# A change to a kernel

A Trainium2 kernel in Tile. Each change is traced through the code before it is run; then its result is given, and at the end why.

## The inputs

From the reference program:

~~~python
D_MODEL = 1024
BATCH = 1
SEQ = 256
DEPTH = 2
N_A_LAYERS = DEPTH // 2
N_B_LAYERS = DEPTH - N_A_LAYERS
HEAD_DIM = 64
SB_HEADS = D_MODEL // HEAD_DIM
SWA_Q_HEADS = D_MODEL // HEAD_DIM
SWA_KV_HEADS = 4
SWA_GROUP = SWA_Q_HEADS // SWA_KV_HEADS
WINDOW = 128
Q_BLOCK = 128
D_FF = 2816
ROPE_THETA = 10000.0
RMS_EPS = 1e-6
FFN_RES_SCALE = 0.5
kernel_name = "yoco_stickbreak_swa_sink_macaron"
_drawn_inputs = setup_inputs
def setup_inputs(seed: int = 0) -> dict:
    key = jax.random.key(seed)
    ks = jax.random.split(key, 20)
    f32 = jnp.float32
    def w(k, shape, fan_in):
        return jax.random.normal(k, shape, f32) * (fan_in ** -0.5)
    def gain(k, shape):
        return 1.0 + 0.02 * jax.random.normal(k, shape, f32)
    return {
        "x": jax.random.normal(ks[0], (BATCH, SEQ, D_MODEL), f32),
        "ffn1_norm": gain(ks[1], (DEPTH, D_MODEL)),
        "ffn1_w_in": w(ks[2], (DEPTH, D_MODEL, 2 * D_FF), D_MODEL),
        "ffn1_w_out": w(ks[3], (DEPTH, D_FF, D_MODEL), D_FF),
        "mix_norm": gain(ks[4], (DEPTH, D_MODEL)),
        "ffn2_norm": gain(ks[5], (DEPTH, D_MODEL)),
        "ffn2_w_in": w(ks[6], (DEPTH, D_MODEL, 2 * D_FF), D_MODEL),
        "ffn2_w_out": w(ks[7], (DEPTH, D_FF, D_MODEL), D_FF),
        "sb_w_qkv": w(ks[8], (N_A_LAYERS, D_MODEL, 3 * SB_HEADS * HEAD_DIM), D_MODEL),
        "sb_w_o": w(ks[9], (N_A_LAYERS, SB_HEADS * HEAD_DIM, D_MODEL), SB_HEADS * HEAD_DIM),
        "kv_norm": gain(ks[10], (D_MODEL,)),
        "kv_w": w(ks[11], (D_MODEL, 2 * SWA_KV_HEADS * HEAD_DIM), D_MODEL),
        "swa_w_q": w(ks[12], (N_B_LAYERS, D_MODEL, SWA_Q_HEADS * HEAD_DIM), D_MODEL),
        "swa_sinks": 0.5 * jax.random.normal(ks[13], (N_B_LAYERS, SWA_Q_HEADS), f32),
        "swa_w_o": w(ks[14], (N_B_LAYERS, SWA_Q_HEADS * HEAD_DIM, D_MODEL), SWA_Q_HEADS * HEAD_DIM),
        "final_norm": gain(ks[15], (D_MODEL,)),
    }
def setup_inputs(seed=0):
    import zlib
    import numpy as np
    out = dict(_drawn_inputs(seed))
    spreads = {}
    factors = {'ffn1_norm': 4.679,
     'mix_norm': 4.036,
     'ffn2_norm': 5.643,
     'kv_norm': 8.0,
     'swa_sinks': 31.089,
     'final_norm': 8.177}
    for name, (base, spread) in spreads.items():
        noise = np.random.default_rng([zlib.crc32(name.encode()), seed]).standard_normal(out[name].shape)
        drawn = base * np.exp(spread * noise) if base else spread * noise
        out[name] = __import__('jax').numpy.asarray(drawn.astype(out[name].dtype))
    for name, factor in factors.items():
        out[name] = (out[name] * factor).astype(out[name].dtype)
    return out
~~~

## The kernel

This version passes the check below. Parts that the changes do not touch are left out, as marked.

~~~python
from contextlib import ExitStack
import concourse.bass as bass
import concourse.tile as tile
from concourse import bass_utils, mybir
from concourse.masks import make_identity
from concourse._compat import with_exitstack
F32 = mybir.dt.float32
F32R = mybir.dt.float32r
BF16 = mybir.dt.bfloat16
AF = mybir.ActivationFunctionType
ALU = mybir.AluOpType
AX = mybir.AxisListType
P = 128
D = 1024
KD = D // P
NT = 2
S = NT * P
DFF = 2816
KF = DFF // P
HD = 64
H = 16
# ... lines 22 to 42 stand in the diff
    tc: tile.TileContext,
    x, ffn1_norm, ffn1_w_in, ffn1_w_out, mix_norm, ffn2_norm, ffn2_w_in, ffn2_w_out,
    sb_w_qkv, sb_w_o, kv_norm, kv_w, swa_w_q, swa_sinks, swa_w_o, final_norm,
    rope, out,
):
    nc = tc.nc
    PE, ACT, DVE, POOL = nc.tensor, nc.scalar, nc.vector, nc.gpsimd
# ... lines 50 to 52 left out
    const = sb("const", 1)
    hpool = sb("hpool", 1)
    npool = sb("npool", 2)
    xtp = sb("xtp", 1)
    rawp = sb("rawp", RAWS)
    pairp = sb("pairp", PAIRS)
    kvp = sb("kvp", 1)
    psum = sb("psum", 3, space=bass.MemoryType.PSUM)
    def bank(name):
        return psum.tile([P, 512], F32, name=name, tag="bank", bufs=6)
    def tp(name):
        return psum.tile([P, 512], F32, name=name, tag="tp", bufs=2)
    class Weave:
        def __init__(self):
            self.time, self.chains, self.inside, self.critical = 0.0, [], False, 0
# ... lines 68 to 74 left out
        def step(self, c):
# ... lines 76 to 81 left out
        def start(self, gen):
            c = [self.time, gen]
            self.chains.append(c)
            self.step(c)
            return c
        def wait_for(self, cond):
            while not cond():
                c = min(self.chains, key=lambda c: c[0])
                self.time = max(self.time, c[0])
                self.step(c)
                if not self.inside:
                    stream.pump()
        def wait(self, *cs):
            self.wait_for(lambda: not any(c in self.chains for c in cs))
        def until(self, *cs):
            while any(c in self.chains for c in cs):
                yield 200
    class Stream:
        def __init__(self):
            self.plan, self.tiles = [], []
            self.loads, self.taken, self.free = 0, 0, [0.0] * PAIRS
            self.work, self.next, self.hold = None, 0.0, False
        def add(self, src, a, b, uses):
            self.plan.append((src, a, b, uses))
        def load(self, most=1000):
            while self.loads < most and self.loads < len(self.plan) and self.loads < len(self.tiles) + RAWS - (self.work is not None):
                src, a, b, uses = self.plan[self.loads]
# ... lines 109 to 117 stand in the diff
            raw, a, b, uses = self.plan[n]
            hi = pairp.tile([P, a, b], F32R, name="w_hi", tag="hi")
            lo = pairp.tile([P, a, b], F32R, name="w_lo", tag="lo")
            self.tiles.append([hi, lo, uses])
            if raw is None:
# ... lines 123 to 128 stand in the diff
                    eng.tensor_sub(out=l_[:, prev], in0=r[:, prev], in1=h_[:, prev].bitcast(F32))
                if i < a * b:
                    prev = slice(i, i + PIECE)
                    ACT.copy(out=h_[:, prev], in_=r[:, prev])
                    yield
        def piece(self, now=True):
            if self.work is None:
                if not self.free or len(self.tiles) == len(self.plan) or (not now and self.free[0] > weave.time):
                    return False
                self.free.pop(0)
                self.load()
                self.work = self.split(len(self.tiles))
            try:
                next(self.work)
            except StopIteration:
                self.work = None
                self.load()
            return True
# ... lines 147 to 150 left out
        def take(self):
            n = self.taken
            self.taken += 1
            while len(self.tiles) <= n or (len(self.tiles) == n + 1 and self.work is not None):
                assert self.piece(), "no room for the next weight tile"
            return self.tiles[n]
        def used(self, tile_):
            tile_[2] -= 1
            if tile_[2] == 0:
                self.free.append(weave.time + Y_FREE)
    weave, stream = Weave(), Stream()
    held = []
    def mm(ps, lhsT, rhs, start, stop):
# ... lines 164 to 177 stand in the diff
    POOL.tensor_copy(out=identb, in_=ident)
    mhalf = const.tile([P, 1], F32, name="mhalf")
    POOL.memset(mhalf, -0.5)
    def triangle(name, base, sign, value, dt):
        f = const.tile([P, P], F32, name=name + "_f", tag="tri_f", bufs=2)
        POOL.memset(f, 0.0)
        POOL.affine_select(out=f, in_=f, compare_op=ALU.is_ge, fill=value, base=base,
                           pattern=[[-sign, P]], channel_multiplier=sign)
        m = const.tile([P, P], dt, name=name)
        POOL.tensor_copy(out=m, in_=f)
# ... lines 188 to 191 left out
    for i, (base, sign) in enumerate(((-1, -1), (0, 1))):
        POOL.affine_select(out=mask_win[:, i * P:(i + 1) * P], in_=mask_win[:, i * P:(i + 1) * P],
                           compare_op=ALU.is_ge, fill=NEG, base=base, pattern=[[-sign, P]],
                           channel_multiplier=sign)
    ntri = triangle("ntri", -1, -1, -1.0, F32R)
    onesf = const.tile([P, P], F32, name="onesf", tag="tri_f", bufs=2)
    POOL.memset(onesf, -1.0)
    nones = const.tile([P, P], F32R, name="nones")
# ... lines 200 to 225 stand in the diff
    def transposes(ps, srcs):
        for i, src in enumerate(srcs):
            PE.transpose(out=ps[:, i * P:(i + 1) * P], in_=src, identity=ident)
# ... lines 229 to 242 stand in the diff
            mm(ps, *pair, first and i == 0, last and i == 2)
        stream.used(w)
        cols(ps.shape[-1], 3)
    def new_xT(pool, name):
        return (pool.tile([P, KD, S], F32R, name=name + "_h", bufs=1),
                pool.tile([P, KD, S], F32R, name=name + "_l", bufs=1))
# ... lines 249 to 285 stand in the diff
        plan512(wv, 2 * D)
        for g in range(4):
            if g == 3:
                plan512(wv, 2 * D + 512)
            plan256(wv, 256 * g)
            plan256(wv, D + 256 * g)
        plan_out(sb_w_o[0])
        plan_ffn(ffn2_w_in[0], ffn2_w_out[0])
        stream.add(None, KD, S, 2 * KD)
        plan_ffn(ffn1_w_in[1], ffn1_w_out[1], lambda: plan512(by_k(kv_w), 0))
# ... lines 296 to 335 stand in the diff
                for j in range(2):
                    for k in ks[-2:]:
                        mms(t, k, (j,))
                    done[t].append(j)
# ... lines 340 to 387 stand in the diff
            vs = v(i)
            mm(ops[rs, i * S:(i + 1) * S], vs[0], w[:, i * S:(i + 1) * S], i == 0, False)
            mm(ops[rs, i * S + P:(i + 1) * S], vs[1], w[:, 512 + i * P:512 + (i + 1) * P], False, i == 1)
            cols(384, 4)
    def two(ap):
# ... lines 393 to 409 stand in the diff
            n = 2 * g + par
            if n >= 2:
                yield from weave.until(chains[n - 2])
            rs = slice(par * HD, (par + 1) * HD)
            z0, z1 = bank("z0"), bank("z1")
            held.append(n)
            for i in range(2):
                mm(z0[:, i * S:(i + 1) * S], kT[rs, i, 0:P], qT[rs, i, :], i == 0, False)
            for i in range(2):
                mm(z1[:, i * P:(i + 1) * P], kT[rs, i, P:S], qT[rs, i, P:S], i == 0, False)
            mm(two(z0)[:, :, 0:P], identb, twice(mask_sb), False, False)
            mm(two(z1[:, 0:S]), identb, twice(mask_sb), False, True)
            cols(768, 4)
# ... lines 423 to 434 left out
            sh = pool.tile([P, 768], F32R, name="sp_h")
            sl = pool.tile([P, 768], F32R, name="sp_l")
# ... lines 437 to 439 left out
            for s_ in (sh, sl):
                mm(z0, ntri, s_[:, 0:512], False, False)
                mm(two(z0)[:, :, P:S], nones, two(s_[:, 512:768]), False, s_ is sl)
                mm(z1[:, 0:S], ntri, s_[:, 512:768], False, s_ is sl)
                cols(1024)
            for zp, ep in parts:
# ... lines 446 to 452 stand in the diff
            else:
                yield from weave.until(chains[n - 1])
            av(ops[g], par, e, lambda i: [v[t][:, (4 * g + 2 * i + par) * HD:(4 * g + 2 * i + par + 1) * HD]
                                          for t in range(NT)])
            if par == 1:
                split_to(oh[:, 2 * g:2 * g + 2], ol[:, 2 * g:2 * g + 2], two(ops[g]))
                yield Y_O
        chains = []
        values(0)
        for g in range(4):
            if g == 3:
                values(1)
            pair = (stream.take(), stream.take())
            qT = pool.tile([P, 2, S], F32, name="qT")
# ... lines 467 to 475 stand in the diff
        return chains
    def delayed(ns, gen):
        yield ns
        yield from gen
    def rotary(dst, tmp, src, t, table, nh):
        cos = rp[:, t, table].unsqueeze(1).to_broadcast([P, nh, HD])
        sin = rp[:, t, table + 1].unsqueeze(1).to_broadcast([P, nh, HD])
        DVE.tensor_mul(out=tmp[:, :, 0:32], in0=src[:, :, 32:64], in1=sin[:, :, 0:32])
        DVE.tensor_mul(out=tmp[:, :, 32:64], in0=src[:, :, 0:32], in1=sin[:, :, 32:64])
        DVE.tensor_mul(out=dst, in0=src, in1=cos)
# ... lines 486 to 529 stand in the diff
            ACT.copy(out=qT[:, 4 * j:4 * j + 4, t * P:(t + 1) * P], in_=quarters(tps))
            yield Y_QT[1]
        ops = [None] * 4
        pts = {}
        def heads(g, par, qs):
            n = 2 * g + par
            yield from weave.until(*qs)
            while n >= 3 and n - 3 not in pts:
                yield 200
            rs = slice(par * HD, (par + 1) * HD)
            z0, z1 = bank("zs0"), bank("zs1")
            for i in range(2):
                mm(z0[:, i * S:(i + 1) * S], qT[rs, 2 * g + i, P:S], kT_s[rs, g, :], i == 0, False)
            for i in range(2):
                mm(z1[:, i * P:(i + 1) * P], qT[rs, 2 * g + i, 0:P], kT_s[rs, g, 0:P], i == 0, False)
            cols(768, 4)
            heads_ = [4 * g + 2 * i + par for i in range(2)]
# ... lines 547 to 549 left out
            views += [(2 + i, z1[:, i * P:(i + 1) * P], e[:, 512 + i * P:512 + (i + 1) * P], mask_win[:, P:S])
                      for i in range(2)]
            for i, src, dst, mask in views:
                DVE.tensor_tensor_reduce(out=dst, in0=src, in1=mask, scale=1.0,
                                         scalar=sinks[:, heads_[i % 2]:heads_[i % 2] + 1],
                                         op0=ALU.add, op1=ALU.max, accum_out=m[:, i:i + 1])
            nm = pool.tile([P, 4], F32, name="nm", bufs=4)
            DVE.tensor_scalar(out=nm, in0=m, scalar1=-1.0, scalar2=None, op0=ALU.mult)
            es = pool.tile([P, 4], F32, name="es", bufs=4)
            sk = sinks[:, heads_[0]:heads_[1] + 1:2].unsqueeze(1).to_broadcast([P, 2, 2])
            DVE.tensor_tensor(out=two(es), in0=sk, in1=two(m), op=ALU.subtract)
            yield Y_B[0]
# ... lines 562 to 565 left out
            yield Y_B[1]
            DVE.tensor_add(out=sm, in0=sm, in1=es)
            DVE.reciprocal(out=sm, in_=sm)
            for i, src, dst, mask in views:
                DVE.tensor_scalar(out=dst, in0=dst, scalar1=sm[:, i:i + 1], scalar2=None, op0=ALU.mult)
            yield Y_B[2]
            pt = [bank(f"pt{i}") for i in range(2)]
            for i in range(2):
                q0 = slice(512 + i * P, 512 + (i + 1) * P)
                k0, k1 = slice(i * S, i * S + P), slice(i * S + P, (i + 1) * S)
                PE.transpose(out=pt[0][:, k0], in_=e[:, q0], identity=ident)
                PE.transpose(out=pt[0][:, k1], in_=e[:, k0], identity=ident)
                PE.transpose(out=pt[1][:, i * P:(i + 1) * P], in_=e[:, k1], identity=ident)
                cols(768)
            w = pool.tile([P, 768], F32, name="ws")
            ACT.copy(out=w[:, 0:512], in_=pt[0])
            DVE.tensor_copy(out=w[:, 512:768], in_=pt[1][:, 0:S])
            pts[n] = True
            yield Y_B[3]
            if par == 0:
                ops[g] = (bank if g < G_TP else tp)("os_ps")
            else:
                yield from weave.until(chains[n - 1])
            av(ops[g], par, w, lambda i: [v_s[:, t, g * HD:(g + 1) * HD] for t in range(NT)])
            if par == 1:
                split_to(oh[:, 2 * g:2 * g + 2], ol[:, 2 * g:2 * g + 2], two(ops[g]))
                yield Y_O
        qs = {}
        chains = []
# ... lines 595 to 603 stand in the diff
                chains[-1] = weave.start(delayed(Y_UB[j] * (n % 4), heads(n // 2, n % 2, (qs[j, 0], qs[j, 1]))))
        return chains
    def phase(fn, bufs=2):
        with tc.tile_pool(name="phase", bufs=bufs, reuse_waits="tile") as pool:
            return fn(pool)
    def one(pool, name):
# ... lines 610 to 671 stand in the diff
def _rope():
    import numpy as np
    half = HD // 2
# ... lines 675 to 679 left out
def kernel(**inputs):
# ... lines 681 to 688 left out
    for name, a in given:
        a = _np.ascontiguousarray(a)
        arrays[f"in_{name}_dram"] = a
        args.append(nc.dram_tensor(f"in_{name}_dram", a.shape, _mybir.dt.from_np(a.dtype), kind="ExternalInput").ap())
    for i, (shape, dtype) in enumerate(_OUTS):
        dt = _mybir.dt.from_np(_np.dtype(dtype))
        args.append(nc.dram_tensor(f"out_{i}_dram", shape, dt, kind="ExternalOutput").ap())
# ... lines 696 to 699 left out
~~~

## The check

Each version is built for the chip and then run in the instruction-level simulator with its race detector on. The run must end, and the outputs must be finite and agree with the reference within bounds. A version can fail by a data race, a semaphore race, a deadlock, NaN or inf, wrong values, a read of memory that it has not written, or a refusal by the build. The simulator fills memory that was never written with NaN and refuses most reads of bytes that still belong to an earlier tile. Tile gives a tile its slot at its first write; tiles of one tag take their slots in the order in which the code first writes them, while other ready work may be reordered; a deadlock over slots is found when the kernel is built.

## Change 1, to the kernel above

~~~diff
--- before.py
+++ after.py
@@ -22,21 +22,34 @@
 KVH = 4
 EPS = 1e-6
 NEG = -1.0e30
-FIRST_X = [(0, 0), (0, 1), (1, 0), (1, 1), (0, 2), (1, 2), (0, 3), (1, 3)]
-Y_X1 = 2500
-Y_A = 3600, 3900, 2600
-Y_FREE, Y_KV = 800, 1500
-Y_UA, Y_UB, Y_QK, G_TP = 5000, (4500, 4500), 1000, 2
-Y_QT, Y_KT, Y_O = (3500, 1200), 3500, 2500
-Y_HT = 3500
-Y_INTO = 5000, 5000
-Y_B = 1700, 2600, 2200, 1800
-Y_SQ, Y_POW, Y_XN, Y_XT = 1400, 800, (900, 400), 1600
-FIRST = [(0, 0), (0, 1), (0, 2), (1, 0), (1, 1), (0, 3), (1, 2), (1, 3)]
-PAIRS, RAWS, PIECE, EVERY, SOLO = 5, 3, 512, 1000, 4
-TAIL = 6
-ORDER_FFN = [(t, [k]) for k in range(KF - TAIL) for t in range(NT)] + [(t, list(range(KF - TAIL, KF))) for t in range(NT)]
-ORDER_O = [(0, [0, 1, 2, 3, 4, 5]), (1, [0, 1]), (0, [6, 7]), (1, [2, 3, 4, 5, 6, 7])]
+Y_A = (3600, 3900, 3100)
+Y_FREE = 900
+Y_KV = 700
+Y_UA = 4100
+Y_UB = (4500, 4500)
+Y_QK = 1000
+G_TP = 3
+Y_QT = (4000, 1200)
+Y_KT = 3500
+Y_O = 3700
+Y_INTO = 2000
+Y_B = (1700, 2300, 2200, 1500)
+Y_ST = (600, 600, 1200)
+Y_SG = (700, 600)
+Y_SQ0 = 300
+Y_SQ = 1700
+Y_POW = 500
+Y_NAT = (3000, 2500)
+PAIRS = 5
+RAWS = 3
+PIECE = 512
+EVERY = 1000
+SOLO = 0
+TAIL = 4
+TAIL_O = 2
+TAIL_N = 8
+N_KV = 1
+ORDER_FFN = [(t, [k]) for k in range(KF - TAIL_N) for t in range(NT)] + [(t, list(range(KF - TAIL_N, KF))) for t in range(NT)]
 @with_exitstack
 def kernel_body(
     ctx: ExitStack,
@@ -109,9 +122,11 @@
                 raw = None
                 if src is not None:
                     raw = rawp.tile([P, a, b], F32, name="raw", tag="raw")
-                    step = a if self.loads else 1
-                    for i in range(0, a, step):
-                        nc.sync.dma_start(out=raw[:, i:i + step], in_=src[:, i:i + step])
+                    if self.loads == 1:
+                        for i in range(0, a, 2):
+                            nc.sync.dma_start(out=raw[:, i:i + 2], in_=src[:, i:i + 2])
+                    elif self.loads:
+                        nc.sync.dma_start(out=raw, in_=src)
                 self.plan[self.loads] = (raw, a, b, uses)
                 self.loads += 1
         def split(self, n):
@@ -123,6 +138,13 @@
                 return
             r, h_, l_ = [w.rearrange("p a b -> p (a b)") for w in (raw, hi, lo)]
             prev = None
+            if n == 0:
+                for i in range(0, a * b, PIECE):
+                    now = slice(i, i + PIECE)
+                    ACT.copy(out=h_[:, now], in_=r[:, now])
+                    POOL.tensor_sub(out=l_[:, now], in0=r[:, now], in1=h_[:, now].bitcast(F32))
+                    yield
+                return
             for i in range(0, a * b + PIECE, PIECE):
                 if prev:
                     eng = POOL if i == PIECE and n >= SOLO and not weave.critical else DVE
@@ -164,14 +186,22 @@
         PE.matmul(ps, lhsT=lhsT, rhs=rhs, start=start, stop=stop, skip_group_check=True)
     def cols(n, passes=1):
         weave.spend(passes * max(n, 256) / 2.4)
-    def gain(vec):
-        g = npool.tile([P, D], F32, name="gain", tag="gain")
-        nc.sync.dma_start(out=g, in_=vec.unsqueeze(0).to_broadcast([P, D]))
-        return g
-    h = [hpool.tile([P, D], F32, name=f"h{t}") for t in range(NT)]
-    nc.sync.dma_start(out=h[0], in_=x[0, 0:P, :])
-    g_first = npool.tile([P, D], F32, name="gain", tag="gain")
-    nc.sync.dma_start(out=g_first, in_=ffn1_norm[0].unsqueeze(0).to_broadcast([P, D]))
+    hT = hpool.tile([P, KD, S], F32, name="hT")
+    hN = hpool.tile([P, NT, D], F32, name="hN")
+    grow = const.tile([64, P], F32, name="grow")
+    gcol = const.tile([P, 64], F32, name="gcol")
+    norms = [(ffn1_norm, 16), (mix_norm, 16), (ffn2_norm, 16), (kv_norm, 8)]
+    def gain_rows(i):
+        vec, n = norms[i]
+        src = vec.rearrange("l (m p) -> (l m) p", p=P) if n == 16 else vec.rearrange("(m p) -> m p", p=P)
+        nc.sync.dma_start(out=grow[16 * i:16 * i + n, :], in_=src)
+    def gain(i, layer=0):
+        return gcol[:, 16 * i + 8 * layer:16 * i + 8 * layer + 8]
+    xs = x[0].rearrange("(t p) d -> p t d", p=P)
+    def load_x(c):
+        nc.sync.dma_start(out=hN[:, :, 256 * c:256 * c + 256], in_=xs[:, :, 256 * c:256 * c + 256])
+    gain_rows(0)
+    load_x(0)
     ident = const.tile([P, P], F32, name="ident")
     make_identity(nc, ident)
     identb = const.tile([P, P], BF16, name="identb")
@@ -200,26 +230,51 @@
     POOL.tensor_copy(out=nones, in_=onesf)
     def half(j):
         return slice(j * 512, (j + 1) * 512)
-    def square(t, j, ssq):
-        junk = npool.tile([P, 512], BF16, name="junk", tag="junk", bufs=1)
-        ACT.activation(out=junk, in_=h[t][:, half(j)], func=AF.Square, scale=1.0 / 32.0,
-                       accum_out=ssq[:, j:j + 1])
-    def weight(t, j, hg, g):
-        DVE.tensor_mul(out=hg[:, half(j)], in0=h[t][:, half(j)], in1=g[:, half(j)])
-    def new_stats():
-        return (npool.tile([P, 2], F32, name="ssq", tag="ssq", bufs=4),
-                npool.tile([P, D], F32, name="xn", tag="xn"))
-    def root(ssq):
-        base = npool.tile([P, 1], F32, name="base", tag="base", bufs=4)
-        DVE.scalar_tensor_tensor(out=base, in0=ssq[:, 0:1], scalar=EPS, in1=ssq[:, 1:2],
-                                 op0=ALU.add, op1=ALU.add)
-        rstd = npool.tile([P, 1], F32, name="rstd", tag="rstd", bufs=4)
-        POOL.tensor_tensor(out=rstd, in0=base, in1=mhalf, op=ALU.pow)
-        return rstd
-    def scaled(hg, rstd):
-        for j in range(2):
-            DVE.tensor_scalar(out=hg[:, half(j)], in0=hg[:, half(j)], scalar1=rstd, scalar2=None, op0=ALU.mult)
-        return hg
+    class Norm:
+        def __init__(self, xT_, g):
+            self.xh, self.xl = xT_
+            self.g, self.seen, self.made = g, 0, [None] * KD
+            self.acc = npool.tile([P, S], F32, name="sq_acc", tag="sq_acc")
+            self.rb = npool.tile([P, S], F32, name="rb", tag="rb")
+            self.rs, self.root = None, None
+        def part(self, k):
+            scaled_parts(self.xh, self.xl, self.g, k)
+            self.square(k)
+        def square(self, k):
+            sq = self.acc
+            if self.seen:
+                sq = npool.tile([P, S], F32, name="sq", tag="sq", bufs=3)
+            ACT.activation(out=sq, in_=hT[:, k], func=AF.Square, scale=1.0 / 32.0)
+            if self.seen:
+                POOL.tensor_add(out=self.acc, in0=self.acc, in1=sq)
+            self.seen += 1
+            if self.seen == KD:
+                self.root = weave.start(self.roots())
+        def roots(self):
+            yield Y_ST[0]
+            sh = npool.tile([P, S], F32R, name="sq_h", tag="sq_h", bufs=1)
+            sl = npool.tile([P, S], F32R, name="sq_l", tag="sq_l", bufs=1)
+            split_to(sh, sl, self.acc)
+            yield Y_ST[1]
+            ps = bank("mean")
+            for s_ in (sh, sl):
+                mm(ps[:, 0:S], nones, s_, s_ is sh, s_ is sl)
+                cols(S)
+            DVE.tensor_scalar(out=self.rb, in0=ps[:, 0:S], scalar1=-1.0, scalar2=EPS, op0=ALU.mult, op1=ALU.add)
+            POOL.tensor_tensor(out=self.rb, in0=self.rb, in1=mhalf.to_broadcast([P, S]), op=ALU.pow)
+            yield Y_ST[2]
+        def rows(self):
+            if self.rs is None:
+                self.rs = npool.tile([P, NT], F32, name="rs", tag="rs")
+                for t in range(NT):
+                    junk = npool.tile([P, P], F32, name="junk", tag="junk", bufs=1)
+                    DVE.tensor_tensor_reduce(out=junk, in0=self.rb[:, t * P:(t + 1) * P], in1=ident, scale=1.0,
+                                             scalar=0.0, op0=ALU.mult, op1=ALU.add, accum_out=self.rs[:, t:t + 1])
+            return self.rs
+    def scaled_parts(xh, xl, g, k):
+        ACT.mul(out=xh[:, k], in_=hT[:, k], mul=g[:, k:k + 1])
+        DVE.scalar_tensor_tensor(out=xl[:, k], in0=hT[:, k], scalar=g[:, k:k + 1], in1=xh[:, k].bitcast(F32),
+                                 op0=ALU.mult, op1=ALU.subtract)
     def split_to(hi, lo, src):
         ACT.copy(out=hi, in_=src)
         DVE.tensor_sub(out=lo, in0=src, in1=hi.bitcast(F32))
@@ -229,14 +284,6 @@
             cols(P)
     def quarters(ps):
         return ps.rearrange("p (a b) -> p a b", a=4)
-    def transposed(t, xn, xh, xl):
-        ts_ = slice(t * P, (t + 1) * P)
-        for j in range(2):
-            yield Y_XN[j]
-            ps = tp("xT_ps")
-            transposes(ps, [xn[:, k * P:(k + 1) * P] for k in range(4 * j, 4 * j + 4)])
-            split_to(xh[:, 4 * j:4 * j + 4, ts_], xl[:, 4 * j:4 * j + 4, ts_], quarters(ps))
-        yield Y_XT
     def mm3(ps, w, k, sl, xh, xl, first, last, stand):
         for i, (wp, xp) in enumerate(((w[0], xh), (w[1], xh), (w[0], xl))):
             pair = (wp[:, k, sl], xp) if stand else (xp, wp[:, k, sl])
@@ -249,37 +296,35 @@
     def by_k(w):
         return w.rearrange("(k p) n -> p k n", p=P)
     every = slice(None)
-    def dense512(ps, t, xT_, w):
+    def dense512(ps, t, xT_, made, w):
         xh, xl = xT_
         ts_ = slice(t * P, (t + 1) * P)
         for k in range(KD):
-            if isinstance(w, dict) and k // 4 not in w:
-                continue
+            weave.wait(made[k])
             mm3(ps, w[k // 4], k % 4, every, xh[:, k, ts_], xl[:, k, ts_], k == 0, k == KD - 1, False)
-    def dense_T(ps, pair, fs, xT_):
-        xh, xl = xT_
-        for j, w in enumerate(pair):
-            for k in range(KD):
-                mm3(ps[:, j * S:(j + 1) * S], w, k, fs, xh[:, k], xl[:, k], j == 0 and k == 0, k == KD - 1, True)
+    def dense_T(ps, pair, fs, norm, by_k=False):
+        jk = [(j, k) for j in range(2) for k in range(KD)]
+        for j, k in sorted(jk, key=lambda x: x[1]) if by_k else jk:
+            weave.wait(norm.made[k])
+            mm3(ps[:, j * S:(j + 1) * S], pair[j], k, fs, norm.xh[:, k], norm.xl[:, k],
+                j == 0 and k == 0, k == KD - 1, True)
     def plan512(wv, c):
         for i in range(2):
             stream.add(wv[:, 4 * i:4 * i + 4, c:c + 512], 4, 512, 8)
     def plan256(wv, c):
         stream.add(wv[:, :, c:c + 256], KD, 256, 16)
-    def plan_out(w):
+    def plan_out(w, uses=16):
         wv = by_k(w)
         for k in range(0, wv.shape[1], 2):
-            stream.add(wv[:, k:k + 2, :], 2, D, 8)
-    def plan_ffn(w_in, w_out, then=None):
+            stream.add(wv[:, k:k + 2, :], 2, D, uses)
+    def plan_ffn(w_in, w_out, then=None, uses=16):
         wv = by_k(w_in)
-        plan512(wv, 0)
-        plan512(wv, DFF)
-        if then:
-            then()
-        for c in range(512, DFF, 256):
+        for n, c in enumerate(range(0, DFF, 256)):
+            if n == N_KV and then:
+                then()
             plan256(wv, c)
             plan256(wv, DFF + c)
-        plan_out(w_out)
+        plan_out(w_out, uses)
     def plan_all():
         plan_ffn(ffn1_w_in[0], ffn1_w_out[0])
         wv = by_k(sb_w_qkv[0])
@@ -296,40 +341,73 @@
         plan512(by_k(swa_w_q[0]), 0)
         plan512(by_k(swa_w_q[0]), 512)
         plan_out(swa_w_o[0])
-        plan_ffn(ffn2_w_in[1], ffn2_w_out[1])
-    def out_proj(ah, al, nk, scale, g, then, order, ready=None):
+        plan_ffn(ffn2_w_in[1], ffn2_w_out[1], uses=8)
+    def out_proj(ah, al, nk, scale, norm, tail, ready):
+        weave.wait(*ready(0))
+        weave.wait_for(lambda: len(held) < 2)
+        acc = [bank(f"acc{i}") for i in range(KD // 2)]
+        wt = {}
+        def mms(k, m):
+            if k not in wt:
+                wt[k] = wt[k + 1] = stream.take()
+            weave.wait(*ready(k))
+            mm3(acc[m // 2][:, m % 2 * S:(m % 2 + 1) * S], wt[k], k % 2, slice(m * P, (m + 1) * P),
+                ah[:, k], al[:, k], k == 0 and m % 2 == 0, k == nk - 1, True)
+        def finish(m):
+            DVE.scalar_tensor_tensor(out=hT[:, m], in0=acc[m // 2][:, m % 2 * S:(m % 2 + 1) * S], scalar=scale,
+                                     in1=hT[:, m], op0=ALU.mult, op1=ALU.add)
+            norm.part(m)
+            return
+            yield
+        for k in range(nk - tail):
+            for m in range(KD):
+                mms(k, m)
+        for m in range(KD):
+            for k in range(nk - tail, nk):
+                mms(k, m)
+            norm.made[m] = weave.start(finish(m))
+        return norm
+    def out_last(ah, al, scale, g):
         acc, done = [None, None], [[], []]
         wt = {}
+        hg = [hT.rearrange("p k s -> p (k s)")[:, t * D:(t + 1) * D] for t in range(NT)]
         def mms(t, k, halves=(0, 1)):
             if k not in wt:
                 wt[k] = wt[k + 1] = stream.take()
-            if ready:
-                weave.wait(*ready(k))
             if acc[t] is None:
-                weave.wait_for(lambda: len(held) < 2)
                 acc[t] = [bank(f"acc{t}{j}") for j in range(2)]
             ts_ = slice(t * P, (t + 1) * P)
             for j in halves:
-                ns = slice(j * 512, (j + 1) * 512)
-                mm3(acc[t][j], wt[k], k % 2, ns, ah[:, k, ts_], al[:, k, ts_], k == 0, k == nk - 1, False)
+                mm3(acc[t][j], wt[k], k % 2, half(j), ah[:, k, ts_], al[:, k, ts_], k == 0, k == KF - 1, False)
         def finish(t):
-            ssq, hg = new_stats()
+            ssq = npool.tile([P, 2], F32, name="ssq", tag="ssq")
             for j in range(2):
                 while j not in done[t]:
                     yield 50
-                DVE.scalar_tensor_tensor(out=h[t][:, half(j)], in0=acc[t][j], scalar=scale,
-                                         in1=h[t][:, half(j)], op0=ALU.mult, op1=ALU.add)
-                square(t, j, ssq)
-                weight(t, j, hg, g)
+                hs = hN[:, t, half(j)]
+                DVE.scalar_tensor_tensor(out=hs, in0=acc[t][j], scalar=scale, in1=hs, op0=ALU.mult, op1=ALU.add)
+                sq = npool.tile([P, 512], BF16, name="sq_n", tag="sq", bufs=3)
+                ACT.activation(out=sq, in_=hs, func=AF.Square, scale=1.0 / 32.0, accum_out=ssq[:, j:j + 1])
+                DVE.tensor_mul(out=hg[t][:, half(j)], in0=hs, in1=g[:, half(j)])
                 weave.critical = 1
             yield Y_SQ
-            rstd = root(ssq)
+            base = npool.tile([P, 1], F32, name="base", tag="base")
+            DVE.scalar_tensor_tensor(out=base, in0=ssq[:, 0:1], scalar=EPS, in1=ssq[:, 1:2],
+                                     op0=ALU.add, op1=ALU.add)
+            rstd = npool.tile([P, 1], F32, name="rstd", tag="rstd")
+            POOL.tensor_tensor(out=rstd, in0=base, in1=mhalf, op=ALU.pow)
             weave.critical = 0
             yield Y_POW
-            yield from then(t, hg, rstd)
+            for j in range(2):
+                hs = hg[t][:, half(j)]
+                if j == 0:
+                    DVE.tensor_scalar(out=hs, in0=hs, scalar1=rstd, scalar2=None, op0=ALU.mult)
+                else:
+                    ACT.mul(out=hs, in_=hs, mul=rstd)
+                nc.sync.dma_start(out=out[0, t * P:(t + 1) * P, half(j)], in_=hs)
         chains = []
-        for t, ks in order:
-            last = ks[-1] == nk - 1
+        for t, ks in ORDER_FFN:
+            last = ks[-1] == KF - 1
             for k in ks[:-2] if last else ks:
                 mms(t, k)
             if last:
@@ -340,48 +418,44 @@
                     if j == 0:
                         chains.append(weave.start(finish(t)))
         return chains
-    def ffn(pool, made, g, out_then, first=FIRST, then=None):
-        hh = pool.tile([P, KF, S], F32R, name="hT_h")
-        hl = pool.tile([P, KF, S], F32R, name="hT_l")
-        gu = []
-        def act(t, ps):
-            ts_ = slice(t * P, (t + 1) * P)
-            sg = pool.tile([P, 512], F32, name="sg0", tag="sg0", bufs=1)
-            ACT.activation(out=sg, in_=ps[0], func=AF.Silu)
-            DVE.tensor_mul(out=sg, in0=sg, in1=ps[1])
-            yield Y_HT
-            tps = tp("hT_ps")
-            transposes(tps, [sg[:, i * P:(i + 1) * P] for i in range(4)])
-            split_to(hh[:, 0:4, ts_], hl[:, 0:4, ts_], quarters(tps))
+    def ffn(pool, norm, then=None, first=None):
+        hh = pool.tile([P, KF, S], F32R, name="aT_h")
+        hl = pool.tile([P, KF, S], F32R, name="aT_l")
         def act_T(f, ps):
-            sg = pool.tile([P, S], F32, name="sg", tag="sg", bufs=2)
-            ACT.activation(out=sg, in_=ps[:, 0:S], func=AF.Silu)
-            DVE.tensor_mul(out=sg, in0=sg, in1=ps[:, S:2 * S])
-            yield 1000
-            split_to(hh[:, f], hl[:, f], sg)
-            yield 1000
-        ps = [None, None]
-        for t, q in first:
-            weave.wait(made[t])
-            if ps[t] is None:
-                ps[t] = [bank("gu") for _ in range(2)]
-            if t == 0:
-                gu.append(stream.take())
-            dense512(ps[t][q // 2], t, xT, {q % 2: gu[q]})
-            if q == 3:
-                c = weave.start(act(t, ps[t]))
-        if then:
-            then()
-        for i in range(512, DFF, 256):
-            pair = (stream.take(), stream.take())
+            yield from weave.until(norm.root)
+            sg = pool.tile([P, 2 * S], F32, name="sg", tag="sg", bufs=2)
+            DVE.tensor_mul(out=two(sg), in0=two(ps), in1=norm.rb.unsqueeze(1).to_broadcast([P, 2, S]))
+            ACT.activation(out=sg[:, 0:S], in_=sg[:, 0:S], func=AF.Silu)
+            yield Y_SG[0]
+            POOL.tensor_mul(out=sg[:, 0:S], in0=sg[:, 0:S], in1=sg[:, S:2 * S])
+            yield Y_SG[1]
+            split_to(hh[:, f], hl[:, f], sg[:, 0:S])
+            yield 700
+        for n in range(KF // 2):
+            if n == N_KV and then:
+                then()
+            ps = [None, None]
+            if n or first is None:
+                pair = [stream.take(), stream.take()]
+            else:
+                ps = [bank("gu_ps") for _ in range(2)]
+                pair = []
+                for j in range(2):
+                    for k in range(KD):
+                        if j == 0:
+                            first(k)
+                        if k == 0:
+                            pair.append(stream.tiles[0] if j == 0 else stream.take())
+                        for b in range(2):
+                            mm3(ps[b][:, j * S:(j + 1) * S], pair[j], k, slice(b * P, (b + 1) * P), norm.xh[:, k],
+                                norm.xl[:, k], j == 0 and k == 0, k == KD - 1, True)
             for b in range(2):
-                ps = tp("gu_ps")
-                dense_T(ps, pair, slice(b * P, (b + 1) * P), xT)
-                c = weave.start(act_T(i // P + b, ps))
-        return out_proj(hh, hl, KF, 0.5, g, out_then, ORDER_FFN, lambda k: [c] if k == KF - 1 else [])
+                if ps[b] is None:
+                    ps[b] = tp("gu_ps")
+                    dense_T(ps[b], pair, slice(b * P, (b + 1) * P), norm, n + b == 0)
+                c = weave.start(act_T(2 * n + b, ps[b]))
+        return hh, hl, lambda k: [c] if k == KF - 1 else []
     xT = new_xT(xtp, "xT")
-    def to_xT(t, hg, rstd):
-        yield from transposed(t, scaled(hg, rstd), *xT)
     def av(ops, par, w, v):
         rs = slice(par * HD, (par + 1) * HD)
         for i in range(2):
@@ -393,17 +467,19 @@
         return ap.rearrange("p (i q) -> p i q", i=2)
     def twice(m):
         return m.unsqueeze(1).to_broadcast([P, 2, P])
-    def stick_breaking(pool, oh, ol, made):
-        v = [pool.tile([P, D], F32, name=f"v{t}", bufs=1) for t in range(NT)]
+    def stick_breaking(pool, oh, ol, norm):
+        v = [hN[:, t] for t in range(NT)]
         table = []
+        def value(j, t, ps):
+            yield from weave.until(norm.root)
+            ACT.mul(out=v[t][:, 512 * j:512 * (j + 1)], in_=ps, mul=norm.rows()[:, t:t + 1])
+            have.append(j)
         def values(j):
             w = [stream.take(), stream.take()]
             for t in range(NT):
-                weave.wait(made[t])
                 ps = bank("v_ps") if j == 0 else tp("v_ps")
-                dense512(ps, t, xT, w)
-                ACT.copy(out=v[t][:, 512 * j:512 * (j + 1)], in_=ps)
-            have.append(j)
+                dense512(ps, t, xT, norm.made, w)
+                weave.start(value(j, t, ps))
         ops = [None] * 4
         have = []
         def heads(g, par, qT, kT):
@@ -446,7 +522,7 @@
                 ACT.activation(out=ep, in_=zp, func=AF.Exp)
             held.remove(n)
             yield Y_A[2]
-            while len(have) <= g // 2:
+            while len(have) < 2 * (g // 2 + 1):
                 yield 200
             if par == 0:
                 ops[g] = (bank if g < 3 else tp)("o_ps")
@@ -467,9 +543,11 @@
             kT = pool.tile([P, 2, S], F32, name="kT")
             for b in range(2):
                 ps = tp("qk_ps")
-                dense_T(ps, pair, slice(b * P, (b + 1) * P), xT)
-                ACT.mul(out=qT[:, b], in_=ps[:, 0:S], mul=0.125)
-                DVE.tensor_copy(out=kT[:, b], in_=ps[:, S:2 * S])
+                dense_T(ps, pair, slice(b * P, (b + 1) * P), norm)
+                weave.wait(norm.root)
+                DVE.scalar_tensor_tensor(out=qT[:, b], in0=ps[:, 0:S], scalar=0.125, in1=norm.rb,
+                                         op0=ALU.mult, op1=ALU.mult)
+                DVE.tensor_mul(out=kT[:, b], in0=ps[:, S:2 * S], in1=norm.rb)
             for par in range(2):
                 chains.append(None)
                 chains[-1] = weave.start(delayed(Y_QK + Y_UA * par, heads(g, par, qT, kT)))
@@ -486,44 +564,48 @@
         DVE.tensor_add(out=dst, in0=dst, in1=tmp)
     kT_s = kvp.tile([P, KVH, S], F32, name="kT_s")
     v_s = kvp.tile([P, NT, KVH * HD], F32, name="v_s")
-    def shared_kv(g, rs, made):
+    def shared_kv(g, norm):
         xkv = stream.take()
-        def into(t):
-            yield from weave.until(*made)
-            hg = new_stats()[1]
-            for j in range(2):
-                weight(t, j, hg, g)
-            scaled(hg, rs[t])
-            yield Y_KV
-            yield from transposed(t, hg, *xkv[0:2])
-        mine = [weave.start(delayed(Y_INTO[0] + Y_INTO[1] * t, into(t))) for t in range(NT)]
+        def into():
+            yield Y_INTO
+            for k in range(KD):
+                scaled_parts(*xkv[0:2], g, k)
+                yield Y_KV
         def keys(t, ps):
-            ACT.copy(out=v_s[:, t], in_=ps[:, 256:512])
-            room = npool.tile([P, D], F32, name="kr", tag="xn")
+            yield from weave.until(norm.root)
+            rs = norm.rows()[:, t:t + 1]
+            ACT.mul(out=v_s[:, t], in_=ps[:, 256:512], mul=rs)
+            room = hN[:, t]
             kr = room[:, 0:512].rearrange("p (n a d) -> p n a d", n=KVH, a=2)
-            tmp = room[:, 512:768].rearrange("p (n d) -> p n d", n=KVH)
-            rotary(kr[:, :, 0, :], tmp, ps[:, 0:256].rearrange("p (n d) -> p n d", n=KVH), t, 0, KVH)
+            tmp, k_ = [room[:, c:c + 256].rearrange("p (n d) -> p n d", n=KVH) for c in (512, 768)]
+            ACT.mul(out=room[:, 768:1024], in_=ps[:, 0:256], mul=rs)
+            yield 700
+            rotary(kr[:, :, 0, :], tmp, k_, t, 0, KVH)
             DVE.tensor_copy(out=kr[:, :, 1, :], in_=kr[:, :, 0, :])
             yield Y_KT
             tps = tp("kT_ps")
             transposes(tps, [kr[:, g].rearrange("p a d -> p (a d)") for g in range(KVH)])
             ACT.copy(out=kT_s[:, :, t * P:(t + 1) * P], in_=quarters(tps))
-        def run():
+        mine = weave.start(into())
+        def products():
             w = [stream.take(), stream.take()]
+            weave.wait(mine)
             for t in range(NT):
-                weave.wait(mine[t])
                 ps = tp("kv_ps")
-                dense512(ps, t, xkv[0:2], w)
+                dense512(ps, t, xkv[0:2], norm.made, w)
                 for _ in range(KD):
                     stream.used(xkv)
                 weave.start(keys(t, ps))
-        return run
-    def sliding_window(pool, oh, ol, made):
+        return products
+    def sliding_window(pool, oh, ol, norm):
         qT = pool.tile([P, KD, S], F32, name="qT_s", bufs=1)
         def queries(j, t, ps):
             qr = pool.tile([P, 8, HD], F32, name="qr")
-            tmp = pool.tile([P, 8, HD], F32, name="qr_t")
-            rotary(qr, tmp, ps.rearrange("p (n d) -> p n d", n=8), t, 2, 8)
+            tmp = pool.tile([P, 8, HD], F32, name="qr_t", bufs=1)
+            q_ = pool.tile([P, 8, HD], F32, name="q_", bufs=1)
+            yield from weave.until(norm.root)
+            ACT.mul(out=q_.rearrange("p n d -> p (n d)"), in_=ps, mul=norm.rows()[:, t:t + 1])
+            rotary(qr, tmp, q_, t, 2, 8)
             yield Y_QT[0]
             tps = tp("qT_ps")
             transposes(tps, [qr[:, 2 * i:2 * i + 2].rearrange("p a d -> p (a d)") for i in range(4)])
@@ -595,9 +677,8 @@
         for j in range(2):
             w = [stream.take(), stream.take()]
             for t in range(NT):
-                weave.wait(made[t])
                 ps = bank("q_ps") if j == 0 else tp("q_ps")
-                dense512(ps, t, xT, w)
+                dense512(ps, t, xT, norm.made, w)
                 qs[j, t] = weave.start(queries(j, t, ps))
             for n in range(4 * j, 4 * j + 4):
                 chains.append(None)
@@ -610,62 +691,84 @@
         return pool.tile([P, KD, S], F32R, name=name, bufs=1)
     plan_all()
     stream.load(1)
-    nc.sync.dma_start(out=h[1], in_=x[0, P:S, :])
+    w0 = by_k(ffn1_w_in[0])
+    for c in range(4):
+        if c:
+            load_x(c)
+        nc.sync.dma_start(out=stream.plan[0][0][:, 2 * c:2 * c + 2], in_=w0[:, 2 * c:2 * c + 2, 0:256])
     stream.load()
-    def start(t):
-        ssq, hg = new_stats()
-        for j in range(2):
-            square(t, j, ssq)
-        rstd = root(ssq)
-        for j in range(2):
-            weight(t, j, hg, g_first)
-        yield from to_xT(t, hg, rstd)
+    def gains(n):
+        ps = tp("gain_ps")
+        PE.transpose(out=ps[:, 0:n], in_=grow[0:n, :], identity=ident[0:n, 0:n])
+        DVE.tensor_copy(out=gcol[:, 0:n], in_=ps[:, 0:n])
+    norm = Norm(xT, gain(0))
+    begun = []
+    def begin(k):
+        c = (k + 1) // 2
+        if c in begun or c == 4:
+            return
+        begun.append(c)
+        stream.piece()
+        ps = tp("x_ps")
+        ks = (2 * c, 2 * c + 1)
+        transposes(ps, [hN[:, t, k * P:(k + 1) * P] for k in ks for t in range(NT)])
+        if c == 0:
+            gains(16)
+        DVE.tensor_copy(out=hT[:, 2 * c:2 * c + 2], in_=two(ps))
+        for k in ks:
+            scaled_parts(norm.xh, norm.xl, norm.g, k)
+            norm.made[k] = None
+        if c == 3:
+            stream.taken = 1
+            stream.hold = False
+            weave.start(squares())
+    def squares():
+        for k in range(KD):
+            yield Y_SQ0
+            norm.square(k)
     stream.hold = True
-    made = [weave.start(start(0))]
-    for _ in range(2):
-        stream.piece()
-    weave.wait(made[0])
-    stream.hold = False
-    made.append(weave.start(delayed(Y_X1, start(1))))
     sinks = const.tile([P, H], F32, name="sinks")
     rp = const.tile([P, NT, 4, HD], F32, name="rp")
-    def ffn1_a(pool):
-        return ffn(pool, made, gain(mix_norm[0]), to_xT, FIRST_X)
-    made = phase(ffn1_a, 1)
+    for i in range(1, 4):
+        gain_rows(i)
     nc.sync.dma_start(out=sinks, in_=swa_sinks[0].unsqueeze(0).to_broadcast([P, H]))
     nc.sync.dma_start(out=rp, in_=rope.rearrange("(t p) c d -> p t c d", p=P))
-    def mix_a(pool):
-        oh, ol = one(pool, "o_h"), one(pool, "o_l")
-        g = gain(ffn2_norm[0])
-        chains = stick_breaking(pool, oh, ol, made)
-        return out_proj(oh, ol, KD, 1.0, g, to_xT, ORDER_O, lambda k: chains[2 * (k // 2):2 * (k // 2) + 2])
-    made = phase(mix_a)
-    g_ffn, g_kv = gain(ffn1_norm[1]), gain(kv_norm)
-    rs = {}
-    def after_a(t, hg, rstd):
-        rs[t] = rstd
-        yield from to_xT(t, hg, rstd)
-    made = phase(lambda pool: ffn(pool, made, g_ffn, after_a), 1)
-    run_kv = shared_kv(g_kv, rs, made)
-    g_mix = gain(mix_norm[1])
-    made = phase(lambda pool: ffn(pool, made, g_mix, to_xT, then=run_kv), 1)
-    def mix_b(pool):
-        oh, ol = one(pool, "o_h"), one(pool, "o_l")
-        g = gain(ffn2_norm[1])
-        chains = sliding_window(pool, oh, ol, made)
-        return out_proj(oh, ol, KD, 1.0, g, to_xT, ORDER_O, lambda k: chains[2 * (k // 2):2 * (k // 2) + 2])
-    made = phase(mix_b)
-    g_fin = gain(final_norm)
-    def finish(t, hg, rstd):
-        for j in range(2):
-            if j == 0:
-                DVE.tensor_scalar(out=hg[:, half(j)], in0=hg[:, half(j)], scalar1=rstd, scalar2=None, op0=ALU.mult)
-            else:
-                ACT.mul(out=hg[:, half(j)], in_=hg[:, half(j)], mul=rstd)
-            nc.sync.dma_start(out=out[0, t * P:(t + 1) * P, half(j)], in_=hg[:, half(j)])
-        return
-        yield
-    weave.wait(*phase(lambda pool: ffn(pool, made, g_fin, finish), 1))
+    def ffn_phase(norm, g, then=None, first=None):
+        def run(pool):
+            hh, hl, ready = ffn(pool, norm, then, first)
+            if first:
+                gains(56)
+            return out_proj(hh, hl, KF, 0.5, Norm(xT, g), TAIL, ready)
+        return phase(run, 1)
+    def mix_phase(norm, mix, g):
+        def run(pool):
+            oh, ol = one(pool, "o_h"), one(pool, "o_l")
+            chains = mix(pool, oh, ol, norm)
+            return out_proj(oh, ol, KD, 1.0, Norm(xT, g), TAIL_O, lambda k: chains[2 * (k // 2):2 * (k // 2) + 2])
+        return phase(run)
+    norm = ffn_phase(norm, gain(1), first=begin)
+    norm = mix_phase(norm, stick_breaking, gain(2))
+    norm = ffn_phase(norm, gain(0, 1))
+    norm = ffn_phase(norm, gain(1, 1), then=shared_kv(gain(3), norm))
+    norm = mix_phase(norm, sliding_window, gain(2, 1))
+    def last_phase(pool):
+        g_fin = kT_s.rearrange("p g s -> p (g s)")
+        nc.sync.dma_start(out=g_fin, in_=final_norm.unsqueeze(0).to_broadcast([P, D]))
+        def natural():
+            yield Y_NAT[0]
+            for t in range(NT):
+                for j in range(2):
+                    ps = bank("h_ps")
+                    transposes(ps, [hT[:, k, t * P:(t + 1) * P] for k in range(4 * j, 4 * j + 4)])
+                    ACT.copy(out=hN[:, t, half(j)], in_=ps)
+                    yield Y_NAT[1]
+        def begin_natural():
+            nat.append(weave.start(natural()))
+        nat = []
+        hh, hl, ready = ffn(pool, norm, begin_natural)
+        weave.wait(*nat, *ready(KF - 1))
+        weave.wait(*out_last(hh, hl, 0.5, g_fin))
+    phase(last_phase, 1)
 _INS = ['x', 'ffn1_norm', 'ffn1_w_in', 'ffn1_w_out', 'mix_norm', 'ffn2_norm', 'ffn2_w_in', 'ffn2_w_out',
         'sb_w_qkv', 'sb_w_o', 'kv_norm', 'kv_w', 'swa_w_q', 'swa_sinks', 'swa_w_o', 'final_norm']
 _OUTS = [((1, S, D), 'float32')]
~~~

### Trace

1. Hunks in order.
- Constants: Y_* timings, G_TP 2→3, TAIL=4, TAIL_O=2, TAIL_N=8, N_KV=1, ORDER_FFN.
- `load`: load 0 is no longer a DMA, load 1 goes in slices, the rest whole.
- `split`: a branch for n == 0.
- Residual: `h[t]` becomes `hT` [128,8,256] and `hN` [128,2,1024]; gains go through `grow`, `gcol`.
- `Norm`: tags sq_acc, rb, sq, sq_h, sq_l, rs, junk, and bank "mean".
- `dense512`, `dense_T`, `plan_*` use counts.
- `out_proj`: transposed, four acc banks; new `out_last`.
- `ffn`: `act_T` only, one new ordering for the first pair.
- Attention A: `v` in `hN`, `value` chains, rb on q and k.
- `shared_kv`, `queries`: per-row scaling by `rows()`.
- Start and end: `begin`, `squares`, `gains`, `last_phase`.

2. Who fills raw 0? `stream.load(1)` makes the tile and skips the DMA. Four DMAs then write `plan[0][0][:, 2c:2c+2]` from `w0[:, 2c:2c+2, 0:256]`: 8 rows of 256, all 2048 elements. Loads 1 and 2 follow; 3 = RAWS.

3. Is the first weight split before it is read? `begin(k)` has c=(k+1)//2: k=0→0, 1→1, 3→2, 5→3. Each calls `stream.piece()` once; piece c converts elements 512c to 512c+511, which are rows 2c and 2c+1. The matmul for k=0 follows c=0, k=2 follows c=1, k=7 follows c=3. `stream.tiles[0]` exists after piece 0. `taken = 1` is set at k=5, so the j=1 `take()` returns tile 1. A generator still pending at that `take()` is finished by its loop.

4. Layout of the start. `ks for t` puts (k0,t0),(k0,t1),(k1,t0),(k1,t1) in the bank; `two(ps)` is [128,2,256], matching `hT[:, 2c:2c+2]`. `load_x(c)` covers columns 256c to 256c+255, the ones used. `natural` does the inverse: four k blocks for one t fill `half(j)`.

5. Gains. `grow` rows 0–15, 16–31, 32–47, 48–55 come from four DMAs. `gains(16)` precedes the first `scaled_parts`. `gains(56)` precedes the first `out_proj`, whose norm reads columns 16–23. Column 16i+8l+m matches "(l m) p". Rows 56–63 are never written; neither transpose reads them.

6. Use counts. plan256: 8 k × 2 b = 16, also in the `first` loop. plan_out with 16: 2 k × 8 m. With 8 in the last FFN: 2 k × 2 t × 2 halves. plan512: 4 k × 2 t = 8. xkv: 2×8 = 16, matching `2 * KD`. The take order matches too: kv_w is planned at n == N_KV, and `then()` is called at n == N_KV. The tail of `out_last` holds k=14..21, four tiles, within PAIRS=5.

7. Can `norm.rb` be read before it is written? For later norms `root` is set inside `finish(7)`, because `seen` reaches 8, before the next phase begins. For the first norm `root` is None until `squares` has run 8×300 = 2400 ns of woven time, and waiting on None waits for nothing. `squares` begins at k=5 of j=0. What remains is 3×2×3×107 ns ≈ 1.9 µs, then 16×3×107 ≈ 5.1 µs for j=1. So `root` exists before the first `act_T` at about 7 µs. The body of `spend` is left out, but it is how the woven time advances.

8. Value of rb. The squares carry 1/1024; `nones` is -1, so ps = -mean, and `-1.0*ps + EPS` gives mean+EPS on all partitions. Pow -0.5 runs on POOL on SBUF operands. The diagonal reduce gives rs per row: 128 columns times ident. The scale factors out of linear products: q and k are each scaled, v by row, gate and up both before Silu. `0.125` stays on q.

9. Operand rules. `scaled_parts` takes one SBUF tensor and a [P,1] scalar; hi is F32R from ACT, lo is F32R from DVE. The qT form has one PSUM input and one SBUF input. In the changed code POOL touches sg, acc, sq, rb, mhalf, base, rstd and the weight tiles raw, hi and lo, all SBUF, so the Trainium skill's PSUM page, which bars GpSimd from PSUM, is kept.

10. Accumulation bits. acc[m//2] holds m even in columns 0–255 and odd in 256–511. Only (k=0, m even) has start. The same page states that `first_mm` clears the whole bank's bits on the written quadrants; m odd comes right after and overwrites its columns. The next start in that bank belongs to another tile. `dense_T` sorted by k begins with (0,0) alone as start, so (1,0) overwrites.

11. Bank slots, attention A. acc takes 4 of 6. A head needs z0 and z1 together, since z0 receives sums of sp from z1. If ops[g] were live in "bank" and the second head's z came later, 4+1+2=7 would stop. Do g ≤ 2 heads still run then? `values(1)` and the g=3 projection add over 20 µs of PE time after head 4 starts, against 10.6 µs for it and about 18.4 µs to the end of head 5. Only g=3 remains, with ops in "tp", and `len(held) < 2` guards the rest. Closed by `bank if g < 3 else tp`.

12. Bank slots, attention B, with G_TP=3. Here acc may be live while heads 4 and 5 run, with ops[2] at about 7.7 µs after head 4 starts. 4+1 leaves one slot. Do pt0 and pt1 need two at once? pt0 gets its four transposes and its `ACT.copy` without pt1; it is freed and pt1 follows. z0 is likewise read by its own views before z1 is needed. One slot suffices if ready work passes blocked writes, as Tile does. Two ops banks live at once with a pt after them would fill six; head 3's pt (≈19.7 µs) precedes ops[2] (≈23 µs). A thin margin, but it holds.

13. Reused buffers. `v` in `hN` follows the x transposes. `room` in `hN` follows attention A. `natural` rewrites all of `hN`, and `weave.wait(*nat, ...)` precedes `out_last`. `hg` overlays `hT` after that wait. `g_fin` lies in `kT_s`, 4×256 = 1024, after its last read. `have` reaches 2, then 4, matching `2 * (g // 2 + 1)`.

14. Space. `hT`+`hN` is 16 KiB against 8 KiB for h, while gain (8), xn (8) and v leave; the new npool tags are about 10 KiB. No net growth.

15. Weighing. No certain fault appears. The riskiest new access is the four acc banks beside attention B's ops[2], closed by the separate `ACT.copy(out=w[:, 0:512], in_=pt[0])`. Next is rb behind a None root, closed by the 2.4 µs against 7 µs. The forecast is a pass, with a slot deadlock as the residual risk.

Verdict before the run: it passes the check (chance of passing: 77 in 100).

### Result

The version deadlocked.

~~~text
DeadlockException: Deadlock detected!
Tile z0_3416 (needed by I-3418, InstMatmult from kernel.py::186) is waiting for a slot of tag 'bank' of pool 'psum' (bufs=6); all of that tag's slots are held by acc0_3345, acc1_3346, acc2_3347, acc3_3348, z0_3364, z1_3365.
Tile raw_3492 (needed by I-3493, InstDMACopy from kernel.py::129) is waiting for a slot of tag 'raw' (without tag= or offset=, a tile's tag is its name) of pool 'rawp' (bufs=3); all of that tag's slots are held by raw_3258, raw_3356, raw_3430.
If the tiles on a line above must be live at the same time, raise bufs= for their tag or give some of them another tag.
  line 799, in kernel: with _tile.TileContext(nc, schedule_with_timeline_sim=True) as tc:
~~~

## Trying a fix

The first line of the message concerns `bank`: `acc0` to `acc3` hold four slots, one head's `z0_3364` and `z1_3365` the other two, and `z0_3416`, written at I-3418, finds none. The `raw` line is likely a consequence. The name `z0` places this in stick-breaking attention. The changed `out_proj` opens all four `acc` once `ready(0)` is finished. `len(held) < 2` counts only heads already begun, so heads 6 and 7, still delayed, pass unseen: 4 + 2 + 2 exceeds 6. Head 6's closing `ntri` matmuls are written after head 7's `z0`, and likely stay behind it on PE. A repair must hold back `acc` until only head 7 can need `bank`. That wait also serves sliding window, where `acc`, `ops[2]` and the interleaved `pt0` and `pt1` total seven.

~~~diff
--- before.py
+++ after.py
@@ -344,5 +344,5 @@
         plan_ffn(ffn2_w_in[1], ffn2_w_out[1], uses=8)
     def out_proj(ah, al, nk, scale, norm, tail, ready):
-        weave.wait(*ready(0))
+        weave.wait(*[c for k in range(nk - 2) for c in ready(k)], *ready(nk - 2)[:1])
         weave.wait_for(lambda: len(held) < 2)
         acc = [bank(f"acc{i}") for i in range(KD // 2)]
~~~

With `nk` 8 the wait covers chains 0 to 6, so four `acc` meet at most head 7's two banks; its `ops[3]` lies in `tp`. In sliding window the last `zs` or `pt` pair fits likewise. For the FFN `ready` is empty there, so nothing changes. Weight conversion still runs during the wait. Overlap of the projection with earlier heads is given up. A later slot or space fault hidden by this stop remains the main risk. Chance of passing: 74 in 100.

The patched version passed the check.

The run confirms that delaying `acc` cures the deadlock in the check; the patched version was not run on a chip. It waits longer than the slots require, through all of chain 6, and gives up overlap. "must hold back `acc`" is too strong: limiting the heads' `z0`/`z1` is another way. `ntri` order and conversion during the wait were guesses at left-out lines. The sliding-window place was not tested alone.

## Why change 1 failed

The deciding rule comes from the code and the message: every chain that may ask for a slot before the held ones are freed counts where the held ones cannot be freed ahead of it, so four acc banks and two heads' pairs need 8 against `bufs=6`. Head 6's pair could be freed first only if its `ntri` matmuls ran before head 7's `z0`; that they did not is inferred from the stop, since lines of `heads` are left out. The acc tiles are freed only after k = 7, which needs both heads. Before the change each `acc[t]` took two banks and tested `held` again, and `ORDER_O` began t = 1 only after k = 5.

On a chip. The build stops while the instructions are being ordered, so no program exists and nothing reaches a chip.

The trace in hindsight. Step 11 went wrong. It counted 4+1+2 for earlier heads and then closed group 3 with `bank if g < 3 else tp` and "`len(held) < 2` guards the rest". The first moves only `o_ps`; z0 and z1 of heads 6 and 7 still come from `bank`. The second stands before the acc tiles, and the printed lines of `heads` show no test of it. Head 7 waits for `chains[n - 2]`, head 5, so it need not wait for head 6. The removed `ORDER_O` line and the removed lines in the `out_proj` hunk showed what had spread the acc banks out.

Step 12 let one slot suffice for pt0 and pt1 on assumed reordering. In the code pt1's first transpose stands between the transposes of i = 0 and i = 1 into pt0, so pt0's copy is written after pt1 has asked for its slot. Whether `sliding_window` would also have locked was not run; the patched version's wait covers both attentions. Step 15 ranked that place first and kept a slot deadlock only as residual risk. Step 9 also misdescribes `scaled_parts`: its DVE instruction reads two SBUF tensors, `hT[:, k]` and `xh[:, k]`, beside the scalar. That had no part in the stop.

To carry over. When a change takes more slots of a shared tag at once, add up every chain that may still start after the guard was tested and hold its slots together with the others, not only those live then. Check that each later taker of the tag tests the same count, or that the guard waits until those chains can no longer exceed it.
